# A change to a kernel

A Trainium2 kernel in Tile. Each change is traced through the code before it is run; then its result is given, and at the end why.

## The inputs

From the reference program:

~~~python
D_MODEL = 1024
BATCH = 1
SEQ = 256
DEPTH = 1
HEAD_DIM = 64
FOX_HEADS = 8
NSA_HEADS = 8
NSA_KV_GROUPS = 2
NSA_HPG = NSA_HEADS // NSA_KV_GROUPS
FOX_WIDTH = FOX_HEADS * HEAD_DIM
NSA_WIDTH = NSA_HEADS * HEAD_DIM
NSA_KV_WIDTH = NSA_KV_GROUPS * HEAD_DIM
CMP_BLOCK = 32
CMP_STRIDE = 16
SEL_BLOCK = 64
SEL_TOPN = 16
WINDOW = 512
FOX_Q_BLOCK = 128
NSA_Q_BLOCK = 64
REL_BUCKETS = 32
REL_MAX_DIST = 128
N_EXPERTS = 32
TOP_K = 4
D_EXPERT = D_MODEL
SWIGLU_LIMIT = 7.0
SWIGLU_ALPHA = 1.702
MOE_BLOCK = 256
RMS_EPS = 1e-6
NEG = -1e30
BIG = 1e9
IN_SIZES = (FOX_WIDTH, FOX_WIDTH, FOX_WIDTH, FOX_HEADS, NSA_WIDTH,
            NSA_KV_WIDTH, NSA_KV_WIDTH, NSA_KV_WIDTH, NSA_KV_WIDTH, NSA_KV_WIDTH, NSA_KV_WIDTH,
            3 * NSA_HEADS, D_MODEL, D_MODEL)
IN_WIDTH = sum(IN_SIZES)
kernel_name = "hybrid_fox_nsa_moe_block"
_drawn_inputs = setup_inputs
def setup_inputs(seed: int = 0) -> dict:
    key = jax.random.key(seed)
    ks = jax.random.split(key, 32)
    f32 = jnp.float32
    L, D, E, F = DEPTH, D_MODEL, N_EXPERTS, D_EXPERT
    def nrm(k, shape, s):
        return jax.random.normal(k, shape, f32) * s
    return {
        "x": nrm(ks[0], (BATCH, SEQ, D), 1.0),
        "c": nrm(ks[1], (BATCH, D), 1.0),
        "w_ada": nrm(ks[2], (L, D, 6 * D), 0.5 * D ** -0.5),
        "b_ada": nrm(ks[3], (L, 6 * D), 0.02),
        "g_mix_pre": 1.0 + nrm(ks[4], (L, D), 0.05),
        "g_mix_post": 1.0 + nrm(ks[5], (L, D), 0.05),
        "w_in": nrm(ks[6], (L, D, IN_WIDTH), D ** -0.5),
        "b_forget": jax.random.uniform(ks[7], (L, FOX_HEADS), f32, 3.0, 6.0),
        "pe_k": nrm(ks[8], (L, CMP_BLOCK, HEAD_DIM), 0.5),
        "pe_v": nrm(ks[9], (L, CMP_BLOCK, HEAD_DIM), 0.5),
        "w_cmp_k": nrm(ks[10], (L, CMP_BLOCK * HEAD_DIM, HEAD_DIM), (CMP_BLOCK * HEAD_DIM) ** -0.5),
        "w_cmp_v": nrm(ks[11], (L, CMP_BLOCK * HEAD_DIM, HEAD_DIM), (CMP_BLOCK * HEAD_DIM) ** -0.5),
        "w_fox_proj": nrm(ks[12], (L, FOX_WIDTH, D), FOX_WIDTH ** -0.5),
        "w_nsa_proj": nrm(ks[13], (L, NSA_WIDTH, D), NSA_WIDTH ** -0.5),
        "w_mix_out": nrm(ks[14], (L, D, D), D ** -0.5),
        "rel_bias": nrm(ks[15], (REL_BUCKETS, NSA_HEADS), 0.5),
        "g_ffn_pre": 1.0 + nrm(ks[16], (L, D), 0.05),
        "g_ffn_post": 1.0 + nrm(ks[17], (L, D), 0.05),
        "w_router": nrm(ks[18], (L, D, E), D ** -0.5),
        "b_router": nrm(ks[19], (L, E), 0.01),
        "w_gate": nrm(ks[20], (L, E, D, F), D ** -0.5),
        "b_gate": nrm(ks[21], (L, E, F), 0.01),
        "w_up": nrm(ks[22], (L, E, D, F), D ** -0.5),
        "b_up": nrm(ks[23], (L, E, F), 0.01),
        "w_down": nrm(ks[24], (L, E, F, D), F ** -0.5),
        "b_down": nrm(ks[25], (L, E, D), 0.01),
    }
def setup_inputs(seed=0):
    import zlib
    import numpy as np
    out = dict(_drawn_inputs(seed))
    spreads = {}
    factors = {'pe_k': 8.0,
     'g_ffn_post': 4.176,
     'b_router': 3.065,
     'b_gate': 8.0,
     'b_up': 8.0,
     'b_down': 8.0}
    for name, (base, spread) in spreads.items():
        noise = np.random.default_rng([zlib.crc32(name.encode()), seed]).standard_normal(out[name].shape)
        drawn = base * np.exp(spread * noise) if base else spread * noise
        out[name] = __import__('jax').numpy.asarray(drawn.astype(out[name].dtype))
    for name, factor in factors.items():
        out[name] = (out[name] * factor).astype(out[name].dtype)
    return out
~~~

## The kernel

This version passes the check below. Parts that the changes do not touch are left out, as marked.

~~~python
import math
from contextlib import ExitStack
import numpy as np
import concourse.bass as bass
import concourse.tile as tile
from concourse import mybir
from concourse._compat import with_exitstack
F32 = mybir.dt.float32
F32R = mybir.dt.float32r
BF = mybir.dt.bfloat16
I32 = mybir.dt.int32
U32 = mybir.dt.uint32
AF = mybir.ActivationFunctionType
OP = mybir.AluOpType
AX = mybir.AxisListType
ET = mybir.EngineType
S, D = 256, 1024
KT = D // 128
NE, TOPK = 32, 4
NBUCKET, MAXDIST = 32, 128
# ... lines 21 to 28 stand in the diff
def shape_constants():
    c = np.zeros((128, C_NP), np.float32)
    f = np.zeros((128, C_NF), np.float32)
    p = np.arange(128)
    c[:, C_ID:C_ID + 128] = np.eye(128)
    f[:, C_U:C_U + 128] = p[:, None] <= p[None, :]
    f[:, C_CM + 128:C_CM + 256] = np.where(p[None, :] <= p[:, None], 0.0, NEG)
    c[:, C_IOTA:C_IOTA + 128] = p[None, :] + 1
    f[:, C_BD:C_BD + 8] = (p[:, None] // 16) == np.arange(8)[None, :]
# ... lines 38 to 47 stand in the diff
    b = np.zeros((32, 768), np.float32)
    dist = 255 - np.arange(384)
    n = np.maximum(dist, 0)
    large = 16 + (np.log(np.maximum(n, 1).astype(np.float32) / np.float32(16.0))
                  / np.float32(math.log(MAXDIST / 16)) * np.float32(16.0)).astype(np.int32)
    bucket = np.where(n < 16, n, np.minimum(large, NBUCKET - 1))
    ok = dist >= 0
    b[bucket[ok], np.arange(384)[ok]] = 1.0
    b[:8, 384:] = np.where(ok, 0.0, NEG)[None, :]
    return np.concatenate([c, f], 1), b
@with_exitstack
def block_kernel(ctx: ExitStack, tc: tile.TileContext, consts_d, buck_d, params_d, relb_d, x_d, xT_d, wada_d, win1_d, win2_d, win3_d,
                 wc_d, wfox_d, wnsa_d, wmix_d, wr_d, bias_d, wg_d, wu_d, wd_d, out_d):
    nc = tc.nc
    PS = bass.MemoryType.PSUM
    pers = ctx.enter_context(tc.tile_pool(name="pers", bufs=1, side="left"))
    pz = ctx.enter_context(tc.tile_pool(name="two", bufs=1, side="left"))
    A_BUFS, B_BUFS, C_BUFS, SPLITS = 7, 5, 3, 3
    poolA = ctx.enter_context(tc.tile_pool(name="strA", bufs=A_BUFS, side="left"))
    ring = [(poolA, "wa")] * A_BUFS
    ring_pos = [0]
    def stream(src, cut=False):
        pool, tag = ring[ring_pos[0] % len(ring)]
        ring_pos[0] += 1
        t = pool.tile([128, 2048], F32, name=tag, tag=tag, **({"bufs": SPLITS} if tag == "sp" else {}))
        n, cols = src.shape[1], src.shape[2]
        v = t[:, :n * cols].rearrange("p (a b) -> p a b", a=n)
        if cut:
            nc.sync.dma_start(v[:, :n // 2, :], src[:, :n // 2, :])
            nc.sync.dma_start(v[:, n // 2:, :], src[:, n // 2:, :])
        else:
            nc.sync.dma_start(v, src)
        return v
    def tile_of(src, n):
        return src.rearrange("p (n c) -> p n c", n=n)
    frA = ctx.enter_context(ExitStack())
    fa = frA.enter_context(tc.tile_pool(name="frA", bufs=1, side="right"))
# ... lines 85 to 87 left out
    fb = frB.enter_context(tc.tile_pool(name="frB", bufs=1, side="right"))
# ... lines 89 to 92 left out
    cst = pers.tile([128, C_NP], F32, name="cst")
    nc.sync.dma_start(cst, consts_d[:, :C_NP])
    xt = pers.tile([128, 2, D], F32, name="xt")
    nc.sync.dma_start(xt, x_d.rearrange("(i p) d -> p i d", p=128))
    ident = cst[:, C_ID:C_ID + 128]
    iota1 = cst[:, C_IOTA:C_IOTA + 128]
# ... lines 99 to 132 left out
        for _ in range(3):
# ... lines 134 to 137 left out
        nc.scalar.activation(scr, src, AF.Square, accum_out=ss)
# ... lines 139 to 145 left out
        ps = ps_pj("cbp")
# ... lines 147 to 151 left out
    ss = pers.tile([128, 2, 2], F32, name="xss")
    for i in range(2):
        for h in range(2):
            square_sum(xt[:, i, h * 512:(h + 1) * 512], xn[i][:, h * 512:(h + 1) * 512], ss[:, i, h:h + 1])
    rx = [rsqrt(ss[:, i], f"xrs{i}") for i in range(2)]
    for i in range(2):
        nc.scalar.mul(xn[i], xt[:, i, :], rx[i])
    pb = ps_t("bps")
    nc.tensor.matmul(pb[:8, :384], relb, buck[:, :384], start=True, stop=True)
    rrev = fb.tile([8, 384], F32, name="rrev", tag="p0", bufs=2)
    nc.vector.tensor_tensor(rrev, pb[:8, :384], buck[:8, 384:], op=OP.add)
    scr = tc.dram_tile([8, 384], F32, name="scr")
    nc.scalar.dma_start(scr, rrev)
    adaT = pers.tile([128, 48], F32, name="adaT")
    def ada(v, qs=range(4)):
        for q in qs:
            for r in range(2):
                n = 8 * v + 2 * q + r
                w = ada_w[v, q][:, r, :]
                nc.vector.tensor_tensor_reduce(out=w, in0=w, in1=cb_, scale=1.0,
                                               scalar=par[:, P_BADA + n:P_BADA + n + 1], op0=OP.mult, op1=OP.add,
                                               accum_out=adaT[:, n:n + 1])
    SH1, SC1, GA1, SH2, SC2, GA2 = (adaT[:, 8 * i:8 * i + 8] for i in range(6))
    a1 = pers.tile([128, KT], F32, name="a1")
    BLK = ["fk", "fq", "fv", "mf0", "mf1", "mn0", "mn1"]
    blk_w = {}
    def load_blk(i):
        blk_w[BLK[i]] = [stream(tile_of(win3_d[2 * i + h], 4)) for h in range(2)]
    nc.sync.dma_start(cstF, consts_d[:, C_NP:])
# ... lines 181 to 188 stand in the diff
    hlo = pz.tile([128, KT, S], F32R, name="hlo", tag="hzl")
    def split(w, n, cols):
        t = pz.tile([128, 2, 1024], F32R, name="wsp", tag="sp", bufs=SPLITS)
        hi, lo = t[:, 0, :], t[:, 1, :]
        hv = hi[:, :n * cols].rearrange("p (a b) -> p a b", a=n)
        lv = lo[:, :n * cols].rearrange("p (a b) -> p a b", a=n)
        nc.scalar.copy(hv, w)
        nc.vector.tensor_tensor(lv, w, hv.bitcast(F32), op=OP.subtract)
        return hv, lv
    def mm_T(ps, q, hv, lv):
        for k2 in range(2):
            kt = 2 * q + k2
            for ct in range(4):
                o = ps[ct // 2][:, (ct % 2) * 256:(ct % 2 + 1) * 256]
                c = slice(ct * 128, (ct + 1) * 128)
                nc.tensor.matmul(o, hv[:, k2, c], hhi[:, kt, :], start=(kt == 0 and ct % 2 == 0), stop=False,
                                 skip_group_check=True)
                nc.tensor.matmul(o, hv[:, k2, c], hlo[:, kt, :], start=False, stop=False, skip_group_check=True)
                nc.tensor.matmul(o, lv[:, k2, c], hhi[:, kt, :], start=False, stop=(kt == KT - 1),
                                 skip_group_check=True)
    def mm_N(ps, q, hv, lv):
        cols = hv.shape[2]
        for k2 in range(2):
            kt = 2 * q + k2
            for i in range(2):
                t = slice(i * 128, (i + 1) * 128)
                nc.tensor.matmul(ps[i][:, :cols], hhi[:, kt, t], hv[:, k2, :], start=(kt == 0), stop=False)
                nc.tensor.matmul(ps[i][:, :cols], hlo[:, kt, t], hv[:, k2, :], start=False, stop=False)
                nc.tensor.matmul(ps[i][:, :cols], hhi[:, kt, t], lv[:, k2, :], start=False, stop=(kt == KT - 1))
# ... lines 218 to 220 left out
        ps = [ps_pj("pjT") for _ in range(2)]
# ... lines 222 to 226 left out
        ps = [ps_pj("pjN") for _ in range(2)]
# ... lines 228 to 233 left out
    for q in range(4):
# ... lines 235 to 244 left out
        for k2 in range(2):
            kt = 2 * q + k2
            src = pt[:, k2 * 256:(k2 + 1) * 256]
# ... lines 248 to 273 left out
    nc.scalar.activation(lf, lf, AF.Exp, scale=-1.0)
    gts = fb.tile([128, 2, 24], F32, name="gts")
    nc.scalar.activation(gts, zg, AF.Exp, scale=-1.0)
# ... lines 277 to 306 left out
    def ev_cmp(b, ps):
        if b == 0:
            for a, (dst, off) in enumerate(((xpk, P_PEK), (xpv, P_PEV))):
                for par_ in range(2):
                    for g in range(2):
                        src = ps[64 * g:64 * g + 64, a, :]
# ... lines 313 to 341 left out
        def f(b, ps):
            nc.scalar.mul(dst[:, 2 * b:2 * b + 2, :], ps, 0.125)
        return f
    def ev_copy(dst):
        def f(b, ps):
            nc.vector.tensor_copy(dst[:, 2 * b:2 * b + 2, :], ps)
# ... lines 348 to 369 left out
    nc.vector.tensor_reduce(mc, lc, axis=AX.X, op=OP.max)
    nc.vector.tensor_tensor(lc, lc, mc[:, :, None].to_broadcast([128, 16, 16]), op=OP.subtract)
    nc.scalar.activation(lc, lc, AF.Exp)
    nc.vector.tensor_reduce(mc, lc, axis=AX.X, op=OP.add)
# ... lines 374 to 415 left out
    def attend(L, v, ops, first, last):
# ... lines 417 to 420 left out
        p0 = fb.tile([128, 2, 256], F32, name="p0", tag="p0", bufs=2)
# ... lines 422 to 427 left out
        for g in range(2):
            nc.tensor.matmul(ops[64 * g:64 * g + 64, 0:256], v(g, 0), p0[:, g, :], start=first, stop=False,
                             skip_group_check=True)
        for g in range(2):
            nc.tensor.matmul(ops[64 * g:64 * g + 64, 128:256], v(g, 1), p1[:, g, :], start=False, stop=last,
                             skip_group_check=True)
# ... lines 434 to 436 left out
    def nsa_pair(j):
        ops = ps_o("nO")
        nc.tensor.matmul(ops[:, :S], vbd[:, 2 * j:2 * j + 2, :].rearrange("p g d -> p (g d)"), pcT, start=True, stop=False,
                         skip_group_check=True)
# ... lines 441 to 447 left out
    def fox_pair(j):
        def decay(sps):
            for g in range(2):
                h = 2 * j + g
                for i, o, n in ((1, 0, 256), (0, 256, 128)):
                    nc.tensor.matmul(sps[:, g, o:o + n], hsn[:, h:h + 1].to_broadcast([128, 128]), XC[:, 0:n],
                                     start=False, stop=False, skip_group_check=True)
                    nc.tensor.matmul(sps[:, g, o:o + n], XC[:, i * 128:(i + 1) * 128],
                                     hs[:, h:h + 1].to_broadcast([128, n]), start=False, stop=True,
                                     skip_group_check=True)
# ... lines 458 to 465 left out
        def f(b, ps):
            (nc.scalar.copy if b else nc.vector.tensor_copy)(mg[:, 4 * c + 2 * b:4 * c + 2 * b + 2, :], ps)
# ... lines 468 to 517 left out
    for half in range(2):
        for br, ws in (("f", w_fox), ("n", w_nsa)):
            ps = ps_s("oP")
            for a in range(2):
                hv, lv = split(ws[a][:, :, half * 512:(half + 1) * 512], 2, 512)
                for k2 in range(2):
                    j = 2 * a + k2
                    for ct in range(4):
                        o = ps[:, ct // 2, (ct % 2) * 256:(ct % 2 + 1) * 256]
                        c = slice(ct * 128, (ct + 1) * 128)
                        nc.tensor.matmul(o, hv[:, k2, c], y_hi[br][:, j, :], start=(j == 0 and ct % 2 == 0), stop=False,
                                         skip_group_check=True)
                        nc.tensor.matmul(o, hv[:, k2, c], y_lo[br][:, j, :], start=False, stop=False,
                                         skip_group_check=True)
                        nc.tensor.matmul(o, lv[:, k2, c], y_hi[br][:, j, :], start=False, stop=(j == 3),
                                         skip_group_check=True)
            for b in range(2):
                n0 = 4 * half + 2 * b
                src = ps[:, b, :].rearrange("p (a t) -> p a t", a=2)
# ... lines 537 to 558 left out
    def route(src, h, i, buf, acc):
# ... lines 560 to 563 left out
        for g in range(4):
            nc.tensor.matmul(acc[32 * g:32 * g + 32, i * 128:(i + 1) * 128], wr2[:, 4 * h + g, :],
                             buf[:, g * 128:(g + 1) * 128], start=(h == 0 and i == 0), stop=(h == 1),
                             skip_group_check=True, tile_position=(0, 32 * g))
# ... lines 568 to 588 left out
    fe = frE.enter_context(tc.tile_pool(name="frE", bufs=1, side="right", reuse_waits="tile"))
# ... lines 590 to 593 left out
    for h in range(2):
        parts = {}
        for a, i in [(0, 0), (0, 1), (1, 0), (1, 1), (2, 0), (3, 0), (2, 1), (3, 1)]:
# ... lines 597 to 599 left out
            with ExitStack() as order:
                if (a, i) == (2, 1):
                    order.enter_context(tc.issue_after(last.ins))
                for k2 in range(2):
# ... lines 604 to 607 left out
                    last = nc.tensor.matmul(mx[i][:, h, :], zhi[:, kt, t], lv[:, k2, :], start=False,
                                            stop=(kt == KT - 1))
        for i in range(2):
            square_sum(mx[i][:, h, :], ps_o("sq"), ss[:, i, h:h + 1])
            nc.vector.tensor_tensor(mgs[h][:, i, :], mx[i][:, h, :], G1[:, h * 512:(h + 1) * 512], op=OP.mult)
        for i in range(2):
            route(mgs[h][:, i, :], h, i, fe.tile([128, 512], F32, name="mTc", tag="mTc", bufs=2), prm)
    r1 = [rsqrt(ss[:, i], f"mrs{i}") for i in range(2)]
    prl = gather_groups(prm, fe, "rMp")
    ss2 = pers.tile([128, 2, 2], F32, name="yss")
    for i in range(2):
        for b in range(2):
            c = slice(b * 512, (b + 1) * 512)
            nc.vector.scalar_tensor_tensor(xt[:, i, c], mgs[b][:, i, :], r1[i], xt[:, i, c], op0=OP.mult, op1=OP.add)
            square_sum(xt[:, i, c], ps_pj("sq"), ss2[:, i, b:b + 1])
    for i in range(2):
        nc.vector.scalar_tensor_tensor(xlg[:, i, :], prl[:, i * 32:i * 32 + 32], r1[i], xlg[:, i, :], op0=OP.mult,
                                       op1=OP.add)
    r2 = [rsqrt(ss2[:, i], f"yrs{i}") for i in range(2)]
    lg = pers.tile([128, 2, 32], F32, name="lg")
    for i in range(2):
        nc.vector.scalar_tensor_tensor(lg[:, i, :], xlg[:, i, :], r2[i], rcb, op0=OP.mult, op1=OP.add)
    v8 = pers.tile([128, 2, 8], F32, name="v8")
    i8 = pers.tile([128, 2, 8], U32, name="i8")
    for i in range(2):
        nc.vector.max(v8[:, i, :], lg[:, i, :])
# ... lines 634 to 640 stand in the diff
        nc.vector.tensor_tensor(oh[:, i], cst[:, C_IOTA:C_IOTA + 32][:, :, None].to_broadcast([128, 32, 4]),
# ... lines 642 to 648 stand in the diff
    nc.tensor.matmul(pq[:, 0:32], ub[:, 0, :], Mb[:, 0, :], start=True, stop=True)
    nc.tensor.matmul(pq[:, 32:64], ub[:, 1, :], Mb[:, 0, :], start=True, stop=False)
    nc.tensor.matmul(pq[:, 32:64], ub[:, 0, :], Mb[:, 1, :], start=False, stop=True)
    nc.tensor.matmul(pq[:, 64:96], ub[:, 1, :], Mb[:, 0, :], start=True, stop=False)
    nc.tensor.matmul(pq[:, 64:96], ub[:, 1, :], Mb[:, 1, :], start=False, stop=True)
    pos = pers.tile([128, 2, 32], F32, name="pos")
    nc.vector.tensor_tensor(pos, pq[:, :64].rearrange("p (i e) -> p i e", i=2), M, op=OP.mult)
    cnt = pers.tile([1, 32], I32, name="cnt")
    nc.vector.tensor_copy(cnt, pq[0:1, 64:96])
    cmaxf = pers.tile([1, 1], F32, name="cmaxf")
    nc.vector.tensor_reduce(cmaxf, pq[0:1, 64:96], axis=AX.X, op=OP.max)
    cmax = pers.tile([1, 1], I32, name="cmax")
# ... lines 661 to 664 left out
    ring[:] = ([(poolB, "wb")] * 3 + [(poolA, "wa")] * 5 + [(poolC, "wc")] * C_BUFS + [(poolA, "wa")] * 2
               + [(poolB, "wb")] * 2 + [(pz, "sp")] * SPLITS)
    ring_pos[0] = 0
    mo = ctx.enter_context(tc.tile_pool(name="moe", bufs=1, side="right", reuse_waits="tile"))
    pm = ctx.enter_context(tc.tile_pool(name="psM", bufs=1, space=PS))
    res = {}
    def new_yacc():
        res["y"] = pz.tile([128, 2, D], F32, name="yacc", tag="hzh")
        nc.gpsimd.memset(res["y"], 0.0)
    def ps_w(name="pw"):
        return pm.tile([128, 512], F32, name=name, tag="pw", bufs=4)
    def ps_x(name="px"):
        return pm.tile([128, 512], F32, name=name, tag="px", bufs=2)
# ... lines 678 to 693 stand in the diff
                else:
                    dve = nc.vector.tensor_scalar(xg[:, kt, :], src, a2[:, kt:kt + 1], SH2[:, kt:kt + 1], op0=OP.mult,
                                                  op1=OP.add)
        return pe, act_, dve
    def glu(gps, act):
        n = act.shape[1]
        nc.vector.tensor_scalar(act, gps, LIMIT, None, op0=OP.min)
        sgm = mo.tile([128, 512], F32, name="sgm", tag="sgm")[:, :n]
        nc.scalar.activation(sgm, act, AF.Sigmoid, scale=ALPHA)
        nc.vector.tensor_tensor(act, act, sgm, op=OP.mult)
    def lift(ups, act):
        nc.vector.tensor_scalar(ups, ups, -LIMIT, LIMIT, op0=OP.max, op1=OP.min)
        nc.vector.scalar_tensor_tensor(act, ups, 1.0, act, op0=OP.add, op1=OP.mult)
    def weigh(dps, wsl, hi, lo):
        nc.scalar.activation(hi, dps, AF.Copy, scale=wsl)
        nc.vector.scalar_tensor_tensor(lo, dps, wsl, hi.bitcast(F32), op0=OP.mult, op1=OP.subtract)
    def add_slots(ps, ys, st, i, h, start, stop):
        for n in range(2):
            nc.tensor.matmul(ps, st[:, i * 128:(i + 1) * 128], ys[n][:, h * 512:(h + 1) * 512],
                             start=(start and n == 0), stop=(stop and n == 1))
    def combine(ys, st):
        for i in range(2):
            for h in range(2):
                cps = ps_c("cc")
# ... lines 718 to 781 stand in the diff
        return [stream(rows_src(w[e], 2 * a, 2), cut=w is wd_d and e == NE - 1 and a == 3) for a in range(4)]
    first = [stream(rows_src(wg_d[0], 2 * a, 2)) for a in (2, 3)]
    ahead = {}
    for w, e in ((wu_d, 0), (wg_d, 1), (wu_d, 1), (wd_d, 0)):
        ahead[w.name, e] = load_w(w, e)
    two = []
    for a, tag in enumerate(("hzh", "hzl")):
        t = pz.tile([128, 2, D], F32, name="w" + tag, tag=tag)
# ... lines 790 to 889 stand in the diff
        with tc.If(nc.values_load(cmax, min_val=0, max_val=S) > 128, preferred_fallthrough_block=False):
# ... lines 891 to 904 stand in the diff
    nc.scalar.activation(s4, e4, AF.Sigmoid, scale=-1.0)
    nc.scalar.activation(e4, e4, AF.Sigmoid)
    nc.vector.reciprocal(s4, s4)
    nc.vector.tensor_tensor(e4, e4, s4, op=OP.mult)
    den = pers.tile([128, 2], F32, name="den")
# ... lines 910 to 934 stand in the diff
            load_ada(5, (q,))
            ada(5, (q,))
# ... lines 937 to 943 stand in the diff
                    nc.tensor.transpose(pt[:, k * 128:(k + 1) * 128],
# ... lines 945 to 973 stand in the diff
            nc.vector.tensor_tensor(yg[i][:, c], total[i, h], G2[:, c], op=OP.mult)
    r = [rsqrt(ss[:, i], f"ors{i}") for i in range(2)]
    for i in range(2):
        for h in range(2):
            c = slice(h * 512, (h + 1) * 512)
            nc.vector.scalar_tensor_tensor(xt[:, i, c], yg[i][:, c], r[i], xt[:, i, c], op0=OP.mult, op1=OP.add)
            nc.sync.dma_start(out_d[i * 128:(i + 1) * 128, c], xt[:, i, c])
def kernel(**inputs):
    import concourse.bacc as _bacc
    from concourse.bass_utils import run_bass_kernel_spmd as _run
    a = {k: np.asarray(v) for k, v in inputs.items()}
    f = lambda n: np.ascontiguousarray(a[n][0])
    col = lambda v: np.ascontiguousarray(v.reshape(-1, 128).T)
    rep = lambda v: np.broadcast_to(v.reshape(1, -1), (128, v.size))
    def pe(v):
        w = v.reshape(16, 2, 64).transpose(2, 1, 0).reshape(64, 32)
        return np.concatenate([w, w], 0)
    c, b = shape_constants()
    params = np.concatenate([col(a["c"][0]), col(a["b_ada"][0]), col(a["g_mix_pre"][0]), col(a["g_mix_post"][0]),
                             col(a["g_ffn_pre"][0]), col(a["g_ffn_post"][0]), pe(a["pe_k"][0]), pe(a["pe_v"][0]),
# ... lines 994 to 998 left out
    nq = cut("nq", 512).reshape(D, 2, 4, 64).transpose(0, 2, 1, 3).reshape(D, 512)
    w_in = np.concatenate([cut("vsl", 128), cut("vwn", 128), cut("ff", 8), cut("ng", 24),
# ... lines 1001 to 1003 left out
    def tiles(v, k, cols):
        v = v.reshape(*v.shape[:-2], v.shape[-2] // (128 * k), k, 128, v.shape[-1] // cols, cols)
        v = np.moveaxis(v, (-5, -2, -3, -4, -1), (-5, -4, -3, -2, -1))
        return v.reshape(*v.shape[:-2], k * cols)
    w_ada = tiles(a["w_ada"][0].T, 2, D)[:, 0]
    w_in3 = tiles(w_in[:, 1312:], 4, 512).transpose(1, 0, 2, 3).reshape(14, 128, 2048)
    experts = lambda n: tiles(a[n][0], 2, D)[:, :, 0]
    mats = lambda v: tiles(v, 2, D)[:, 0]
    arrays = {
        "consts": c, "bucket_consts": b, "params": params, "rel_bias": a["rel_bias"],
        "x": a["x"][0], "xT": tiles(a["x"][0].T, KT, S)[0, 0], "w_ada": w_ada,
        "w_in1": tiles(w_in[:, :800], 2, 800)[:, 0], "w_in2": tiles(w_in[:, 800:1312], 2, 512)[:, 0], "w_in3": w_in3, "w_cmp": np.concatenate([cmpw("w_cmp_k"), cmpw("w_cmp_v")], 1),
        "w_fox_proj": mats(a["w_fox_proj"][0]),
# ... lines 1017 to 1023 stand in the diff
    feed, args = {}, []
    for n, v in arrays.items():
        v = np.ascontiguousarray(v)
        feed[f"in_{n}_dram"] = v
        args.append(nc.dram_tensor(f"in_{n}_dram", v.shape, mybir.dt.from_np(v.dtype), kind="ExternalInput").ap())
    args.append(nc.dram_tensor("out_0_dram", (S, D), F32, kind="ExternalOutput").ap())
    with tile.TileContext(nc) as tc:
        block_kernel(tc, *args)
    r = _run(nc, [feed], core_ids=[0])
    return r.results[0]["out_0_dram"].reshape(1, S, D)
~~~

## The check

Each version is built for the chip and then run in the instruction-level simulator with its race detector on. The run must end, and the outputs must be finite and agree with the reference within bounds. A version can fail by a data race, a semaphore race, a deadlock, NaN or inf, wrong values, a read of memory that it has not written, or a refusal by the build. The simulator fills memory that was never written with NaN and refuses most reads of bytes that still belong to an earlier tile. Tile gives a tile its slot at its first write; tiles of one tag take their slots in the order in which the code first writes them, while other ready work may be reordered; a deadlock over slots is found when the kernel is built. The race detector takes semaphore waits and drains, with what follows from them, as order. Queue order serves between TensorE's matmuls and transposes, except in the row-tile case below; on another engine it does not order a compute instruction's write after an earlier compute instruction's read, whatever the distance. It also counts as data races, when nothing orders them, two engines on one PSUM bank and 32-partition quadrant, reads included; two matmuls from different row tiles of one tiling mode into one bank and quadrant; and two Pool instructions in which different Q7 cores both read or both write the same 16 partitions, the cores being counted from each operand's start partition. A wait on an engine's compute instruction covers its earlier compute instructions. Most reads of SBUF or PSUM bytes last written under another tensor's name are refused, padding included.

## Change 1, to the kernel above

~~~diff
--- before.py
+++ after.py
@@ -21,8 +21,8 @@
 NEG = -1e30
 EPS = 1e-6
 LIMIT, ALPHA = 7.0, 1.702
-CH = 64
-C_ID, C_IOTA, C_SLOT, C_ES, C_QM, C_NP = 0, 128, 256, 259, 291, 297
+SL = 32
+C_ID, C_IOTA, C_SLOT, C_ES, C_NP = 0, 128, 256, 259, 291
 C_U, C_CM, C_BD, C_RV, C_HS, C_FL, C_NF = 0, 128, 384, 392, 394, 402, 530
 P_C, P_BADA, P_GPRE, P_GPOST, P_GFPRE, P_GFPOST, P_PEK, P_PEV, P_BF, P_BR, P_N = (
     0, 8, 56, 64, 72, 80, 88, 120, 152, 160, 192)
@@ -38,10 +38,8 @@
     f[:, C_RV] = p >= 31
     f[:, C_RV + 1] = 1.0
     c[:, C_SLOT] = p % 32 + 1
-    c[:, C_SLOT + 1] = p % 64 + 1
+    c[:, C_SLOT + 1] = np.where(p < 128 - SL, p + SL + 1, -1)
     c[:, C_SLOT + 2] = p + 1
-    c[:, C_QM:C_QM + 4] = (p[:, None] // 32) == np.arange(4)[None, :]
-    c[:, C_QM + 4:C_QM + 6] = (p[:, None] // 64) == np.arange(2)[None, :]
     f[:, C_HS:C_HS + 8] = ((p[:, None] % 32) == np.arange(8)[None, :]) & (p[:, None] < 96)
     c[:, C_ES:C_ES + 32] = (p[:, None] % 32) == np.arange(32)[None, :]
     f[:, C_FL:C_FL + 128] = np.eye(128)[::-1]
@@ -181,8 +179,17 @@
     btr = stream(bass.AP(tensor=scr.tensor, offset=scr.offset, ap=[[1, 128], [384, 8], [1, 256]]))
     wc = stream(wc_d.rearrange("p (r d) -> p r d", r=32))
     wck, wcv = wc[:, 0:16, :], wc[:, 16:32, :]
-    biasf = pers.tile([96, D], F32, name="biasf")
-    nc.sync.dma_start(biasf, bias_d)
+    bb = pers.tile([96, 3, D], BF, name="bb")
+    es3 = pers.tile([96, 32], BF, name="es3")
+    nc.gpsimd.tensor_copy(es3, cst[:96, C_ES:C_ES + 32])
+    bsrc = [stream(tile_of(bias_d[:, 0:2 * D], 2)), stream(tile_of(bias_d[:, 2 * D:], 1))]
+    for m in range(3):
+        bs = bsrc[m // 2][:96, m % 2, :]
+        nc.gpsimd.tensor_copy(bb[:, m, :], bs)
+        for g in (1, 2, 2):
+            r = slice(32 * g, 32 * g + 32)
+            nc.gpsimd.tensor_tensor(bs[r, :], bs[r, :], bb[r, m, :], op=OP.subtract)
+            nc.gpsimd.tensor_copy(bb[r, m, :], bs[r, :])
     wr = fa.tile([128, KT, 32], F32, name="wr")
     nc.sync.dma_start(wr, wr_d.rearrange("p (k e) -> p k e", k=KT))
     hhi = pz.tile([128, KT, S], F32R, name="hhi", tag="hzh")
@@ -634,7 +641,7 @@
         nc.vector.max_index(i8[:, i, :], v8[:, i, :], lg[:, i, :])
     f8 = pers.tile([128, 2, 8], F32, name="f8")
     nc.vector.tensor_scalar(f8, i8, 1.0, None, op0=OP.add)
-    oh = fa.tile([128, 2, 32, 4], F32, name="oh")
+    oh = fe.tile([128, 2, 32, 4], F32, name="oh")
     M = pers.tile([128, 2, 32], F32, name="M")
     Mb = pers.tile([128, 2, 32], BF, name="Mb")
     for i in range(2):
@@ -642,7 +649,7 @@
                                 f8[:, i, None, 0:4].to_broadcast([128, 32, 4]), op=OP.is_equal)
     nc.vector.tensor_reduce(M, oh, axis=AX.X, op=OP.add)
     nc.vector.tensor_copy(Mb, M)
-    ub = fa.tile([128, 2, 128], BF, name="ub")
+    ub = fe.tile([128, 2, 128], BF, name="ub")
     nc.vector.tensor_copy(ub[:, 0, :], ucum)
     nc.vector.tensor_copy(ub[:, 1, :], ones)
     pq = ps_t("pq")
@@ -678,16 +685,17 @@
     def ps_c(name="pcc"):
         return pm.tile([128, 512], F32, name=name, tag="pcc", bufs=2)
     def gather(ohs, xg):
+        n = ohs.shape[2]
         for b in range(2):
             ps = ps_x("gx")
             for k in range(4):
                 kt = 4 * b + k
                 for i in range(2):
-                    pe = nc.tensor.matmul(ps[:, k * 128:(k + 1) * 128], xt[:, i, kt * 128:(kt + 1) * 128], ohs[:, i],
+                    pe = nc.tensor.matmul(ps[:, k * n:(k + 1) * n], xt[:, i, kt * 128:(kt + 1) * 128], ohs[:, i],
                                           start=(i == 0), stop=(i == 1))
             for k in range(4):
                 kt = 4 * b + k
-                src = ps[:, k * 128:(k + 1) * 128]
+                src = ps[:, k * n:(k + 1) * n]
                 if k % 2:
                     act_ = nc.scalar.activation(xg[:, kt, :], src, AF.Identity, bias=SH2[:, kt:kt + 1],
                                                 scale=a2[:, kt:kt + 1])
@@ -718,64 +726,57 @@
                 add_slots(cps, ys, st, i, h, True, True)
                 dst = res["y"][:, i, h * 512:(h + 1) * 512]
                 nc.vector.tensor_tensor(dst, cps, dst, op=OP.add)
-    def slot_rows(e, st, shift, col):
+    def slots(st, e, n, col, shift):
         pb_ = ps_x("pb")
-        nc.tensor.matmul(pb_[:, :S], esel[:, e:e + 1].to_broadcast([32, 128]), posT, start=True, stop=True)
-        nc.vector.tensor_scalar(st, pb_[:, :S], -float(shift), cst[:, C_SLOT + col:C_SLOT + col + 1], op0=OP.add,
-                                op1=OP.is_equal)
-    def onehot(e, c, reps):
-        oh1 = mo.tile([128, 2, 128], F32, name="oh1", tag="oh1")
-        w = 128 // reps
+        k = 128 // n
+        for d in range(n):
+            nc.tensor.matmul(pb_[d * k:(d + 1) * k, :], es3[:, e + d:e + d + 1].to_broadcast([96, k]), rw, start=True,
+                             stop=True, skip_group_check=True, tile_position=(0, d * k))
+        src = pb_[:, 0:S]
+        ids = cst[:, C_SLOT + col:C_SLOT + col + 1]
+        if shift:
+            nc.vector.tensor_scalar(st, src, -float(shift), ids, op0=OP.add, op1=OP.is_equal)
+        else:
+            nc.vector.tensor_scalar(st, src, ids, None, op0=OP.is_equal)
+        wsl = mo.tile([128, 1], F32, name="wsl", tag=f"wsl{n}")
+        wst = mo.tile([128, S], F32, name="wst", tag="sgm")
+        nc.vector.tensor_tensor_reduce(out=wst, in0=st.bitcast(F32), in1=pb_[:, S:2 * S], scale=1.0, scalar=0.0,
+                                       op0=OP.mult, op1=OP.add, accum_out=wsl)
+        return wsl
+    def onehot(oh, e, first, n):
         for i in range(2):
             src = pos[:, i, e:e + 1]
-            if c:
+            if first:
                 pc_ = mo.tile([128, 1], F32, name="posc", tag="posc", bufs=2)
-                nc.vector.tensor_scalar(pc_, src, -128.0 * c, None, op0=OP.add)
+                nc.vector.tensor_scalar(pc_, src, -float(first), None, op0=OP.add)
                 src = pc_
-            nc.vector.tensor_scalar(oh1[:, i, :].rearrange("p (a s) -> p a s", a=reps),
-                                    iota1[:, None, :w].to_broadcast([128, reps, w]), src, r2[i], op0=OP.is_equal,
-                                    op1=OP.mult)
-        return oh1
-    def slot_weights(e, c, reps):
-        oh1 = onehot(e, c, reps)
-        wsl = mo.tile([128, 4], F32, name="wsl", tag="wsl", bufs=2)
-        pw_ = ps_x("pwsl")
-        for i in range(2):
-            nc.tensor.matmul(pw_[:, 0:1], oh1[:, i], W[:, i, e:e + 1], start=(i == 0), stop=(i == 1))
-        if reps == 1:
-            nc.vector.tensor_copy(wsl[:, 0:1], pw_[:, 0:1])
-        else:
-            q = C_QM if reps == 4 else C_QM + 4
-            nc.vector.tensor_scalar(wsl[:, 0:reps], cst[:, q:q + reps], pw_[:, 0:1], None, op0=OP.mult)
-        return wsl
+            nc.vector.tensor_scalar(oh[:, i, :], iota1[:, :n], src, r2[i], op0=OP.is_equal, op1=OP.mult)
     def turn(act, aT):
         n = act.shape[1]
         pt = ps_x("aTp")
         for b in range(n // 128):
             nc.tensor.transpose(pt[:, b * 128:(b + 1) * 128], act[:, b * 128:(b + 1) * 128], ident)
         nc.scalar.copy(aT[:, 0:n], pt[:, 0:n])
-    def products(ps, e, m, lhs, w, reps):
-        M, N = 128 // reps, min(512, D // reps)
-        for r in range(reps):
-            k = slice(32 * m, 32 * m + 32)
-            nc.tensor.matmul(ps[r * M:(r + 1) * M, :N], cst[k, C_ES + e:C_ES + e + 1].to_broadcast([32, M]),
-                             biasf[k, r * N:(r + 1) * N], start=True, stop=False, skip_group_check=True,
-                             tile_position=(32 * m, r * M))
+    Q = D // 4
+    def products(ps, e, m, lhs, w):
+        for r in range(4):
+            nc.tensor.matmul(ps[r * SL:(r + 1) * SL, :Q], es3[:, e:e + 1].to_broadcast([96, SL]),
+                             bb[:, m, r * Q:(r + 1) * Q], start=True, stop=False, skip_group_check=True,
+                             tile_position=(0, r * SL))
         for kt in range(KT):
-            for r in range(reps):
-                nc.tensor.matmul(ps[r * M:(r + 1) * M, :N], lhs(kt), w[kt // 2][:, kt % 2, r * N:(r + 1) * N],
-                                 start=False, stop=(kt == KT - 1), skip_group_check=True, tile_position=(0, r * M))
+            for r in range(4):
+                nc.tensor.matmul(ps[r * SL:(r + 1) * SL, :Q], lhs(kt), w[kt // 2][:, kt % 2, r * Q:(r + 1) * Q],
+                                 start=False, stop=(kt == KT - 1), skip_group_check=True, tile_position=(0, r * SL))
     def products_128(ps, e, m, lhs, w):
-        k = slice(32 * m, 32 * m + 32)
         for h in range(2):
-            nc.tensor.matmul(ps[h], cst[k, C_ES + e:C_ES + e + 1].to_broadcast([32, 128]),
-                             biasf[k, h * 512:(h + 1) * 512], start=True, stop=False)
+            nc.tensor.matmul(ps[h], es3[:, e:e + 1].to_broadcast([96, 128]), bb[:, m, h * 512:(h + 1) * 512],
+                             start=True, stop=False)
         for kt in range(KT):
-            rows = w(kt) if callable(w) else w[kt // 2][:, kt % 2, :]
+            rows = w(kt)
             for h in range(2):
                 nc.tensor.matmul(ps[h], lhs(kt), rows[:, h * 512:(h + 1) * 512], start=False, stop=(kt == KT - 1))
     engs = [ET.PE, ET.Activation, ET.DVE]
-    xg, rv, act, ysst = {}, {}, {}, {}
+    xg, rv, act, wts = {}, {}, {}, {}
     def load_w(w, e):
         if (w.name, e) in ahead:
             return ahead.pop((w.name, e))
@@ -790,100 +791,84 @@
         nc.sync.dma_start(t, rows_src(wg_d[0], 2 * a, 2))
         two.append(t)
     ahead[wg_d.name, 0] = two + first
-    def by_count(e, few, many):
-        with tc.If(rv[e] > CH, preferred_fallthrough_block=False) as cmp:
-            many()
-        with cmp.Else():
-            with tc.If(rv[e] > 32, preferred_fallthrough_block=False) as cmp2:
-                few(2)
-            with cmp2.Else():
-                few(4)
-    def gather_pair(e):
-        o2 = mo.tile([128, 2, 2, CH], F32, name="oh2", tag="oh2")
-        for i in range(2):
-            for d in range(2):
-                nc.vector.tensor_scalar(o2[:, i, d], iota1[:, :CH], pos[:, i, e + d:e + d + 1], r2[i], op0=OP.is_equal,
-                                        op1=OP.mult)
-        x2 = mo.tile([128, KT, 2, CH], F32, name="xg2", tag="xg", bufs=2)
-        last = gather(o2.rearrange("p i d s -> p i (d s)"), x2.rearrange("p k e s -> p k (e s)"))
+    def gather4(e):
+        o4 = mo.tile([128, 2, 128], F32, name="oh1", tag="oh1")
+        for d in range(4):
+            onehot(o4[:, :, d * SL:(d + 1) * SL], e + d, 0, SL)
+        x4 = mo.tile([128, KT, 128], F32, name="xg4", tag="xg")
+        last = gather(o4, x4)
         with ExitStack() as order:
             for ins in last:
                 order.enter_context(tc.issue_after(ins.ins))
-            for d in range(2):
-                xg[e + d] = x2[:, :, d, :]
+            for d in range(4):
+                xg[e + d] = x4[:, :, d * SL:(d + 1) * SL]
                 rv[e + d] = nc.values_load(cnt[0:1, e + d:e + d + 1], engines=engs)
     def big(name):
         return mo.tile([128, D], F32, name=name, tag="big")
-    def gate_full(ps, w, e, c, x1, a):
-        gather(onehot(e, c, 1), x1)
-        products_128(ps, e, 0, lambda kt: x1[:, kt, :], w)
-        for h in range(2):
-            glu(ps[h], a[:, h * 512:(h + 1) * 512])
-    def up_full(ps, w, e, x1, a):
-        products_128(ps, e, 1, lambda kt: x1[:, kt, :], w)
-        for h in range(2):
-            lift(ps[h], a[:, h * 512:(h + 1) * 512])
-    def turn_full(a, aT):
-        for h in range(2):
-            turn(a[:, h * 512:(h + 1) * 512], aT[:, h * 512:(h + 1) * 512])
-    def down_full(dps, w, e, c, aT, ys, st):
-        products_128(dps, e, 2, lambda kt: aT[:, kt * 128:(kt + 1) * 128], w)
-        wsl = slot_weights(e, c, 1)
-        slot_rows(e, st, 128 * c, 2)
-        for h in range(2):
-            weigh(dps[h], wsl[:, 0:1], ys[0][:, h * 512:(h + 1) * 512], ys[1][:, h * 512:(h + 1) * 512])
-    def new_ps():
-        return [ps_w() for _ in range(2)]
-    def new_act():
-        return mo.tile([128, D], F32, name="act", tag="act", bufs=2)
     def new_ys():
         t = pz.tile([128, 2, D], F32R, name="ys", tag="hzl")
-        return [t[:, n, :] for n in range(2)], mo.tile([128, S], F32R, name="st", tag="st")
-    def new_x1():
-        return big("xg1").rearrange("p (k s) -> p k s", k=KT)
-    def expert_gate(e):
-        w, ps = load_w(wg_d, e), new_ps()
-        act[e], x1 = new_act(), new_x1()
-        xg[e] = xg[e], x1
-        def few(reps):
-            n = D // reps
-            products(ps[0], e, 0, lambda kt: xg[e][0][:, kt, 0:128 // reps], w, reps)
-            glu(ps[0][:, :n], act[e][:, 0:n])
-        by_count(e, few, lambda: gate_full(ps, w, e, 0, x1, act[e]))
-    def expert_up(e, before):
-        w, ps = load_w(wu_d, e), new_ps()
-        def few(reps):
-            before()
-            n = D // reps
-            products(ps[0], e, 1, lambda kt: xg[e][0][:, kt, 0:128 // reps], w, reps)
-            lift(ps[0][:, :n], act[e][:, 0:n])
-        def many():
-            before()
-            up_full(ps, w, e, xg[e][1], act[e])
-        by_count(e, few, many)
-    def expert_down(e, w):
-        ys, st = ysst[e] = new_ys()
-        aT, dps = big("aT"), new_ps()
-        def few(reps):
-            n = D // reps
-            turn(act[e][:, 0:n], aT[:, 0:n])
-            av = aT[:, 0:n].rearrange("p (b r s) -> p b r s", b=n // 128, r=reps)
-            products(dps[0], e, 2, lambda kt: av[:, kt % (n // 128), kt // (n // 128), :], w, reps)
-            wsl = slot_weights(e, 0, reps)
-            slot_rows(e, st, 0, 0 if reps == 4 else 1)
-            s = mo.tile([128, 512], F32, name="s", tag="sgm")[:, :n]
-            nc.scalar.copy(s, dps[0][:, :n])
-            for r in range(reps):
-                c = slice(r * n, (r + 1) * n)
-                weigh(s, wsl[:, r:r + 1], ys[0][:, c], ys[1][:, c])
-        def many():
-            turn_full(act[e], aT)
-            down_full(dps, w, e, 0, aT, ys, st)
-        by_count(e, few, many)
+        return [t[:, n, :] for n in range(2)]
+    def new_st(tag="st"):
+        return mo.tile([128, S], F32R, name="st", tag=tag)
+    def rest(e, f):
+        with tc.If(rv[e] > SL, preferred_fallthrough_block=False):
+            f(1)
+            with tc.If(rv[e] > 2 * SL, preferred_fallthrough_block=False):
+                f(2)
+                with tc.If(rv[e] > 3 * SL, preferred_fallthrough_block=False):
+                    f(3)
+    def gate(e, x, w, a):
+        ps = ps_w()
+        products(ps, e, 0, lambda kt: x[:, kt, :], w)
+        glu(ps[:, :Q], a)
+    def up(e, x, w, a):
+        ps = ps_w()
+        products(ps, e, 1, lambda kt: x[:, kt, :], w)
+        lift(ps[:, :Q], a)
+    def down(e, a, w, y, p0):
+        aT = mo.tile([128, Q], F32, name="aT", tag="aT", bufs=2)
+        turn(a, aT)
+        av = aT.rearrange("p (b r s) -> p b r s", b=2, r=4)
+        ps = ps_w()
+        products(ps, e, 2, lambda kt: av[:, kt % 2, kt // 2, :], w)
+        for r in range(4):
+            (nc.scalar.copy if r % 2 else nc.vector.tensor_copy)(y[p0:p0 + SL, r * Q:(r + 1) * Q],
+                                                                 ps[r * SL:(r + 1) * SL, :Q])
+    def split_slots(y, wsl):
+        ys = new_ys()
+        for h in range(2):
+            c = slice(h * 512, (h + 1) * 512)
+            weigh(y[:, c], wsl, ys[0][:, c], ys[1][:, c])
+        return ys
+    def rest_front(e, wg, wu):
+        a3 = mo.tile([128, 3, Q], F32, name="act3", tag="act3")
+        xr = mo.tile([128, KT, 96], F32, name="xr", tag="big")
+        def f(c):
+            if c == 1:
+                o3 = mo.tile([128, 2, 96], F32, name="oh3", tag="oh1")
+                onehot(o3, e, SL, 96)
+                gather(o3, xr)
+            x, a = xr[:, :, (c - 1) * SL:c * SL], a3[:, c - 1, :]
+            gate(e, x, wg, a)
+            up(e, x, wu, a)
+        rest(e, f)
+        return a3
+    def rest_back(e, a3, wd):
+        with tc.If(rv[e] > SL, preferred_fallthrough_block=False):
+            y = big("y3")
+            nc.vector.memset(y, 0.0)
+            st = new_st()
+            wsl = slots(st, e, 1, 1, 0)
+            down(e, a3[:, 0, :], wd, y, 0)
+            with tc.If(rv[e] > 2 * SL, preferred_fallthrough_block=False):
+                down(e, a3[:, 1, :], wd, y, SL)
+                with tc.If(rv[e] > 3 * SL, preferred_fallthrough_block=False):
+                    down(e, a3[:, 2, :], wd, y, 2 * SL)
+            combine(split_slots(y, wsl), st)
     def overflow():
         def rows_of(w, e):
             def f(kt):
-                t = mo.tile([128, D], F32, name="wrow", tag="xg", bufs=2)
+                t = mo.tile([128, D], F32, name="wrow", tag="xg")
                 nc.sync.dma_start(t, w[e][kt // 2][:, kt % 2 * D:(kt % 2 + 1) * D])
                 return t
             return f
@@ -891,14 +876,31 @@
             for e in range(NE):
                 r_e = nc.values_load(cnt[0:1, e:e + 1], min_val=0, max_val=S)
                 with tc.If(r_e > 128, preferred_fallthrough_block=False):
-                    x1, a, aT = new_x1(), pz.tile([128, 2, D], F32, name="acto", tag="hzl")[:, 0, :], big("aT")
-                    gate_full(new_ps(), rows_of(wg_d, e), e, 1, x1, a)
-                    up_full(new_ps(), rows_of(wu_d, e), e, x1, a)
-                    turn_full(a, aT)
-                    ys, st = new_ys()
-                    down_full(new_ps(), rows_of(wd_d, e), e, 1, aT, ys, st)
+                    o1 = mo.tile([128, 2, 128], F32, name="oh1", tag="oh1")
+                    onehot(o1, e, 128, 128)
+                    x1 = big("xg1").rearrange("p (k s) -> p k s", k=KT)
+                    a = pz.tile([128, 2, D], F32, name="acto", tag="hzl")[:, 0, :]
+                    gather(o1, x1)
+                    ps = [ps_w() for _ in range(2)]
+                    products_128(ps, e, 0, lambda kt: x1[:, kt, :], rows_of(wg_d, e))
+                    for h in range(2):
+                        glu(ps[h], a[:, h * 512:(h + 1) * 512])
+                    ps = [ps_w() for _ in range(2)]
+                    products_128(ps, e, 1, lambda kt: x1[:, kt, :], rows_of(wu_d, e))
+                    for h in range(2):
+                        lift(ps[h], a[:, h * 512:(h + 1) * 512])
+                    aT = big("aT")
+                    for h in range(2):
+                        turn(a[:, h * 512:(h + 1) * 512], aT[:, h * 512:(h + 1) * 512])
+                    ps = [ps_w() for _ in range(2)]
+                    products_128(ps, e, 2, lambda kt: aT[:, kt * 128:(kt + 1) * 128], rows_of(wd_d, e))
+                    st = new_st()
+                    wsl = slots(st, e, 1, 2, 128)
+                    ys = new_ys()
+                    for h in range(2):
+                        weigh(ps[h], wsl, ys[0][:, h * 512:(h + 1) * 512], ys[1][:, h * 512:(h + 1) * 512])
                     combine(ys, st)
-    gather_pair(0)
+    gather4(0)
     e4 = pers.tile([128, 2, 4], F32, name="e4")
     s4 = pers.tile([128, 2, 4], F32, name="s4")
     nc.vector.tensor_tensor(e4, v8[:, :, 0:4], v8[:, :, 0:1].to_broadcast([128, 2, 4]), op=OP.subtract)
@@ -910,25 +912,31 @@
     nc.vector.tensor_reduce(den, e4, axis=AX.X, op=OP.add)
     nc.vector.reciprocal(den, den)
     nc.vector.tensor_tensor(e4, e4, den[:, :, None].to_broadcast([128, 2, 4]), op=OP.mult)
-    W = pers.tile([128, 2, 32], F32, name="W")
+    W = mo.tile([128, 2, 3, 32], F32, name="W", tag="act3")
     oh = mo.tile([128, 2, 32, 4], F32, name="ohW", tag="oh1")
     for i in range(2):
         nc.vector.tensor_tensor(oh[:, i], cst[:, C_IOTA:C_IOTA + 32][:, :, None].to_broadcast([128, 32, 4]),
                                 f8[:, i, None, 0:4].to_broadcast([128, 32, 4]), op=OP.is_equal)
         nc.vector.tensor_tensor(oh[:, i], oh[:, i], e4[:, i, None, :].to_broadcast([128, 32, 4]), op=OP.mult)
-    nc.vector.tensor_reduce(W, oh, axis=AX.X, op=OP.add)
-    r2i = pers.tile([128, 2], F32, name="r2i")
-    for i in range(2):
-        nc.vector.reciprocal(r2i[:, i:i + 1], r2[i])
-        nc.vector.tensor_scalar(W[:, i, :], W[:, i, :], r2i[:, i:i + 1], None, op0=OP.mult)
+    nc.vector.tensor_reduce(W[:, :, 0, :], oh, axis=AX.X, op=OP.add)
+    for g in (1, 2):
+        nc.vector.tensor_copy(W[:, :, g, :], W[:, :, 0, :])
     pqt = ps_x("pqT")
     for i in range(2):
         nc.tensor.transpose(pqt[:32, i * 128:(i + 1) * 128], pos[:, i, :], ident)
-    esel = pers.tile([32, 32], BF, name="esel")
-    nc.vector.tensor_copy(esel, cst[:32, C_ES:C_ES + 32])
-    posT = pers.tile([32, S], BF, name="posT")
-    nc.vector.tensor_copy(posT, pqt[:32, :S])
+        nc.tensor.transpose(pqt[:96, S + i * 128:S + (i + 1) * 128], W[:, i, :, :].rearrange("p g e -> p (g e)"), ident)
+    rw = mo.tile([96, 2 * S], BF, name="rw")
+    nc.gpsimd.memset(rw, 0.0)
+    nc.vector.tensor_copy(rw[:32, 0:S], pqt[:32, 0:S])
+    wT = mo.tile([96, S], F32, name="wT", tag="sgm")
+    nc.vector.tensor_copy(wT, pqt[:96, S:2 * S])
+    nc.vector.tensor_copy(rw[:, S:2 * S], wT)
+    for g in (1, 2, 2):
+        r = slice(32 * g, 32 * g + 32)
+        nc.vector.tensor_tensor(wT[r, :], wT[r, :], rw[r, S:2 * S], op=OP.subtract)
+        nc.vector.tensor_copy(rw[r, S:2 * S], wT[r, :])
     gp2 = pers.tile([128, KT], F32, name="gp2")
+    done, wu = None, {}
     for e in range(NE + 1):
         if NE - 10 < e < NE - 1 and e % 2 == 0:
             q = (e - NE + 8) // 2
@@ -937,7 +945,7 @@
         if e == NE - 1:
             nc.vector.tensor_tensor(gp2, GA2, par[:, P_GFPOST:P_GFPOST + 8], op=OP.mult)
         if e == NE:
-            G2 = mo.tile([128, D], F32, name="G2", tag="act", bufs=2)
+            G2 = big("G2")
             for b in range(2):
                 pt = ps_x("gT2")
                 for k in range(4):
@@ -945,29 +953,46 @@
                                         gp2[:, 4 * b + k:4 * b + k + 1].to_broadcast([128, 128]), ident)
                 nc.scalar.copy(G2[:, b * 512:(b + 1) * 512], pt)
         if e < NE:
-            expert_gate(e)
+            wg = load_w(wg_d, e)
+            a = mo.tile([128, Q], F32, name="act", tag="act", bufs=2)
+            gate(e, xg[e], wg, a)
             if e == 0:
                 new_yacc()
-            if e % 2 == 1 and e + 1 < NE:
-                gather_pair(e + 1)
-            expert_up(e, (lambda: combine(*ysst[e - 2])) if e > 1 else (lambda: None))
+            if done is not None:
+                combine(*done)
+                done = None
+            wu = load_w(wu_d, e)
+            up(e, xg[e], wu, a)
+            if e % 4 == 3 and e + 1 < NE:
+                gather4(e + 1)
+            act[e] = a
         if e:
             w = load_w(wd_d, e - 1)
             if e == NE - 1:
                 ahead[wd_d.name, e] = load_w(wd_d, e)
                 overflow()
-            if e == NE:
-                total = {(i, h): (ps_w if h else ps_c)("tot") for i in range(2) for h in range(2)}
-                for (i, h), ps in total.items():
-                    nc.tensor.matmul(ps, ident, res["y"][:, i, h * 512:(h + 1) * 512], start=True, stop=False)
-                    add_slots(ps, *ysst[NE - 2], i, h, False, False)
-            expert_down(e - 1, w)
+            p = e - 1
+            if p % 4 == 0:
+                y4 = mo.tile([128, D], F32, name="y4", tag="y4")
+            if p % 4 == 1:
+                st4 = new_st("st4")
+                wsl4 = slots(st4, p - 1, 4, 0, 0)
+            down(p, act[p], w, y4, SL * (p % 4))
+            rest_back(p, act3, w)
+            if p % 4 == 3 and p < NE - 1:
+                done = split_slots(y4, wsl4), st4
+        if e < NE:
+            act3 = rest_front(e, wg, wu)
+    total = {(i, h): (ps_w if h else ps_c)("tot") for i in range(2) for h in range(2)}
     for (i, h), ps in total.items():
-        add_slots(ps, *ysst[NE - 1], i, h, False, True)
+        nc.tensor.matmul(ps, ident, res["y"][:, i, h * 512:(h + 1) * 512], start=True, stop=False)
+    ys = split_slots(y4, wsl4)
+    for (i, h), ps in sorted(total.items(), key=lambda x: x[0][1]):
+        add_slots(ps, ys, st4, i, h, False, True)
     ss = pers.tile([128, 2, 2], F32, name="oss")
-    yg = [mo.tile([128, D], F32, name="yg0", tag="big"), mo.tile([128, D], F32, name="yg1", tag="act", bufs=2)]
-    for i in range(2):
-        sq = mo.tile([128, D], F32, name="osq", tag="xg", bufs=2)
+    yg = [poolA.tile([128, D], F32, name="yg", tag="wa") for i in range(2)]
+    for i in range(2):
+        sq = poolA.tile([128, D], F32, name="osq", tag="wa")
         for h in range(2):
             c = slice(h * 512, (h + 1) * 512)
             square_sum(total[i, h], sq[:, c], ss[:, i, h:h + 1])
@@ -1017,7 +1042,7 @@
         "w_nsa_proj": mats(a["w_nsa_proj"][0].reshape(2, 4, 64, D).transpose(1, 0, 2, 3).reshape(512, D)),
         "w_mix_out": mats(a["w_mix_out"][0]),
         "w_router": a["w_router"][0].reshape(KT, 128, NE).transpose(1, 0, 2).reshape(128, KT * NE),
-        "biases": np.concatenate([a["b_gate"][0], a["b_up"][0], a["b_down"][0]], 0),
+        "biases": np.tile(np.concatenate([a["b_gate"][0], a["b_up"][0], a["b_down"][0]], 1), (4, 1)),
         "w_gate": experts("w_gate"), "w_up": experts("w_up"), "w_down": experts("w_down"),
     }
     nc = _bacc.Bacc("TRN2", target_bir_lowering=False, num_devices=1)
~~~

### Trace

1. Hunks in order.
   - Constants: `SL = 32` replaces `CH`; `C_QM` goes; slot column 1 becomes `p + 33` for p < 96, else -1.
   - Biases: fp32 `biasf` becomes bf16 `bb` [96,3,1024], split into three terms on Pool from two streamed tiles; `es3` is added.
   - `oh` and `ub` move from `fa` to `fe`.
   - `gather` takes its width from `ohs`.
   - `slots`, `onehot`, `products` and `products_128` are rewritten. `rw` holds positions and weights.
   - Expert helpers: `gather4`, `rest`, `gate`, `up`, `down`, `rest_front`, `rest_back`, `split_slots`. Tags `xg`, `oh1`, `big`, `act3`, `y4`, `st`, `st4` have one buffer each; `act` and `aT` have two.
   - `overflow` is inlined.
   - W becomes three copies, tag `act3`, and is no longer divided by r2.
   - Main loop: `G2` moves from tag `act` (two buffers) to `big`; the `rest_*` calls are added.
   - Tail: one `split_slots`; `yg` and `osq` go to `poolA`.
   - Host: `biases` is concatenated on axis 1 and tiled four times.

2. Bias values. The host gives [128, 3072]; `tile_of(bias_d[:, 0:2 * D], 2)` is [128,2,1024], and the third part is [128,1,1024]. For m=0, rows 0-95 get bf16(b). With g=1, rows 32-63 hold the first residual; g=2 done twice leaves the second residual in rows 64-95. `es3[:, e]` has ones at rows e, 32+e and 64+e, so a K=96 product sums the three terms. The values are right.

3. Do the Pool instructions at partitions 32 and 64 clash with the one at 0? Partitions 32-63 are cores 2 and 3 in the whole copy, cores 0 and 1 in the slice. The slice subtract reads `bb[r, m, :]`, which the copy wrote, so a dependency wait separates them, and each copy in the g loop reads what its subtract wrote. Between m=0's last slice copy and m=1's whole copy no byte is shared; whether 16-partition overlap alone counts there is not settled by the printed lines. This stays a possible race.

4. `slots`, n=4: k=32, and d=0..3 write quadrants 0-3 at `tile_position=(0, d * k)`, all from row 0, with 512 columns: one bank exactly. `rw[:32, 0:S]` holds positions (at most 256, exact in bf16); rows 32-95 of that half are zero from the `memset`. The weight half is split as in step 2, from `wT`, whose 96 rows are all written. Column 1 matches positions 33..128, and -1 never matches a position. Since `st` is now unscaled, dropping the division by r2 is consistent.

5. Layouts. `gate` leaves act[32r+s, j] for column 256r+j. After `turn`, (b, r, s) gives kt = 2r+b, and `av[:, kt % 2, kt // 2, :]` reads that. `down` moves quadrant r to rows p0..p0+31 of y: y4 rows 0, 32, 64, 96 for p%4 = 0..3. All 128 rows are written before `split_slots`. `y3` is cleared first, so its rows 96-127 are not unwritten.

6. Streaming. The ring has 3+5+3+2+2+3 = 18 places; the first 18 streams are wg0's two, wu0, wg1, wu1 and wd0. At e=2, wg2 takes places of wg0[2,3] and wu0[0,1], last read in `rest_front(0)` at e=0. At e=31 wg31, wu31, wd30 and wd31 need 16. No cycle here.

7. Tag `hzh`. wg0[0] lives there. `new_yacc()` runs at e=0 after `gate`, yet `rest_front(0, wg, wu)` later reads wg0 again. Must the memset wait for a release that follows the If? Yes. Nothing in `rest_front(0)` reads `res["y"]`, so there is no data cycle; it turns on whether the scheduler may place the If ahead of the blocked memset. Not settled by the printed lines, so a risk of deadlock only.

8. Tag `hzl`. wg0[1] is last read in `rest_front(0)`; the first `new_ys` follows at e=1. `done` from p=3 (e=4) is consumed by `combine(*done)` at e=5, before `rest_back(4)` needs `hzl`. This one is in order.

9. Tag `act3`. W is read by the transposes before the loop. Then `rest_back(p, act3, w)` precedes `rest_front(e, wg, wu)` in each trip, so one buffer serves.

10. Tag `big`, one buffer, by `def big(name): return mo.tile([128, D], F32, name=name, tag="big")` in a pool with `bufs=1`. First trips: e=0 writes `xr`, freed within `rest_front(0)`; e=1 writes `y3`, freed by `split_slots` inside `rest_back(0)`, then `xr` again. A middle trip, e=16: `y3` for p=15, then `xr` for e=16, each dead before the next. At e=31 `overflow` uses `xg1` then `aT`; `xg1` is last read by the up products, before `turn` fills `aT`.

11. Last trip, e=32. `G2 = big("G2")` is first written by `nc.scalar.copy(G2[:, b * 512:(b + 1) * 512], pt)`. In the same trip, after `down(31, ...)`, `rest_back(31, act3, w)` runs `y = big("y3")` and `nc.vector.memset(y, 0.0)`. Is G2 dead by then? No: its last reads are `nc.vector.tensor_tensor(yg[i][:, c], total[i, h], G2[:, c], op=OP.mult)` in the tail. So y3's first write needs the release of G2, and that release needs the tail multiply.

12. Can the tail multiply come first? `total[i, h]` is opened by `nc.tensor.matmul(ps, ident, res["y"][...])`. The `combine(split_slots(y, wsl), st)` in `rest_back(31)` writes `res["y"]` from y3. The cycle is: y3 memset → y3 → combine → `res["y"]` → total → multiply → release of G2 → y3 memset. First writes of one tag keep code order, so y3 cannot be given the slot before G2. Only the running value of `rv[31] > SL` decides whether the If body executes; its instructions are built and need slots whatever the counts are.

13. Did the earlier version have this? G2 then sat on tag `act` with two buffers, and `big` held `aT`; the move in this hunk makes the new overlap. The remaining tail is sound: `yg` and `osq` take four of the seven `wa` buffers.

14. Weighing. The `big` cycle between G2 and y3 is fixed by code order and true dependencies, so it holds on every schedule and is expected to be met while slots are allotted at build. The `hzh` memset may strike earlier, with the same kind of failure. The Pool core overlap is only possible and would need a run. The forecast is a deadlock.

Verdict before the run: it deadlocks (chance of passing: 4 in 100).

### Result

The version deadlocked.

~~~text
DeadlockException: Deadlock detected!
Tile y3_29218 (needed by I-29217, BassTileConditionalBlock from kernel.py::857) is waiting for a slot of tag 'big' of pool 'moe' (bufs=1); all of that tag's slots are held by G2_29158.
If the tiles on a line above must be live at the same time, raise bufs= for their tag or give some of them another tag.
  line 1055, in kernel: with tile.TileContext(nc) as tc:
~~~

## Trying a fix

Steps 11 and 12 found this: `y3_29218` is the tile of `rest_back(31)`, and `G2_29158` holds the only `big` buffer of pool `moe`. G2 needs a slot outside `big`; `wa` of `poolA`, already home to `yg` and `osq`, has seven.

~~~diff
--- before.py
+++ after.py
@@ -946,5 +946,5 @@
             nc.vector.tensor_tensor(gp2, GA2, par[:, P_GFPOST:P_GFPOST + 8], op=OP.mult)
         if e == NE:
-            G2 = big("G2")
+            G2 = poolA.tile([128, D], F32, name="G2", tag="wa")
             for b in range(2):
                 pt = ps_x("gT2")
~~~

With G2 outside `big`, y3 waits only for the preceding `xr`. At G2's first write only wd31's at most four streamed tiles still need `wa`; the tail then uses five of seven slots, and no space is added. The scheduler had reached the last expert, so the `hzh` worry of step 7 looks settled. The Pool core overlap of step 3, hidden until now by the build failure, is the main remaining risk. Chance of passing: 66 in 100.

The patched version passed the check.

The run confirms that taking G2 off `big` cures the deadlock, while G2 can still be prepared before `down(31, ...)`. It gives up nothing of the change but one line's tag. "G2 needs a slot outside `big`" is too strong: writing G2 after the loop, behind `rest_back(31)`, would also end the overlap, though no run tested that. The patched version was not run on a chip.

## Why change 1 failed

The rule is that one slot serves one live tile and that tiles of a tag are first written in code order; it comes from the check's description. A tile under an If takes its slot when the kernel is built, whatever the count turns out to be.

Before the change, G2 shared tag `act`, with two buffers, with `act[31]`, and the later `yg1` could wait for `act[31]` to be released. From G2's first write on, `big` served only `aT` and then `yg0`, so nothing that `res["y"]` or `total` depended on waited for G2.

On a chip. The build stops while the instructions are being ordered, so no program exists and nothing reaches a chip.

The trace in hindsight. Steps 11 and 12 decided the case and hold: they found G2 and `y3` live together on `big`, and closed the cycle through `res["y"]` and `total`.

Step 4 is wrong where it says that `st` is now unscaled: `slot_rows` wrote it unscaled before too. Dropping the division by `r2` is right because the weights are now summed through `st` and no longer through `oh1`, which is scaled by `r2`.

Two doubts were left open. Step 7 asked whether the yacc memset on `hzh` blocks `rest_front(0)`; step 3 asked about Pool cores between m=0's last slice copy and m=1's whole copy. The patched version keeps both sets of lines, so the build and the race detector accept them. Step 3 was wrong to leave open whether the overlap alone counts: the check's description counts two Pool instructions in which different cores both read or both write the same 16 partitions, with no shared byte asked for. The pass means that the detector found no such pair unordered; the printed lines do not show which wait orders this one.

To carry over. When a tile is moved to a one-buffer tag, list every later request for that tag up to the tile's last read, those inside helpers and conditional blocks included, and check that none of them must finish before that read can happen.
